# A change to a kernel

A Trainium2 kernel in raw Bass. Each change is traced through the code before it is run; then its result is given, and at the end why.

## The inputs

From the reference program:

~~~python
D_MODEL = 1024
BATCH = 1
SEQ = 512
DEPTH = 2
N_MIXERS = 2
N_NSA_LAYERS = (DEPTH + N_MIXERS - 1) // N_MIXERS
N_SSD_LAYERS = DEPTH // N_MIXERS
NSA_HEADS = 16
NSA_HEAD_DIM = 64
NSA_KV_GROUPS = 4
NSA_HEADS_PER_GROUP = NSA_HEADS // NSA_KV_GROUPS
COMP_BLOCK = 32
COMP_STRIDE = 16
COMP_HIDDEN = 256
SEL_BLOCK = 64
N_SELECT = 16
N_LOCAL_BLOCKS = 2
WINDOW = 512
N_BRANCHES = 3
WIN_Q_BLOCK = 128
SEL_Q_BLOCK = 16
NSA_Q_DIM = NSA_HEADS * NSA_HEAD_DIM
NSA_KV_DIM = NSA_KV_GROUPS * NSA_HEAD_DIM
NSA_PROJ_DIM = NSA_Q_DIM + 2 * N_BRANCHES * NSA_KV_DIM + NSA_HEADS * N_BRANCHES
SSD_EXPAND = 2
SSD_D_INNER = SSD_EXPAND * D_MODEL
SSD_HEAD_DIM = 64
SSD_HEADS = SSD_D_INNER // SSD_HEAD_DIM
SSD_GROUPS = 4
SSD_STATE = 128
SSD_CONV = 4
SSD_CHUNK = 128
SSD_CONV_DIM = SSD_D_INNER + 2 * SSD_GROUPS * SSD_STATE
SSD_PROJ_DIM = SSD_D_INNER + SSD_CONV_DIM + SSD_HEADS
FFN_HIDDEN = 2816
FFN_CONV = 3
RMS_EPS = 1e-6
NEG_INF = -1e30
SEL_FORCE = 1e9
DEPTH_2 = 1
CHUNK = 64
def setup_inputs(seed=0):
    out = dict(first_inputs(seed))
    for name, value in second_inputs(seed + 1).items():
        if name != "x":
            out[name + "_2"] = value
    return out
def setup_inputs(seed=0):
    import zlib
    import numpy as np
    out = dict(_drawn_inputs(seed))
    spreads = {}
    factors = {'ssd_conv_b': 3.601, 'ssd_d': 3.685, 'ada_b_2': 3.679, 'norm_gains_2': 8.0}
    for name, (base, spread) in spreads.items():
        noise = np.random.default_rng([zlib.crc32(name.encode()), seed]).standard_normal(out[name].shape)
        drawn = base * np.exp(spread * noise) if base else spread * noise
        out[name] = __import__('jax').numpy.asarray(drawn.astype(out[name].dtype))
    for name, factor in factors.items():
        out[name] = (out[name] * factor).astype(out[name].dtype)
    return out
~~~

## The kernel

This version passes the check below. Parts that the changes do not touch are left out, as marked.

~~~python
from contextlib import ExitStack
import numpy as np
import concourse.bass as bass
from concourse import mybir
F32 = mybir.dt.float32
F32R = mybir.dt.float32r
ALU = mybir.AluOpType
ACT = mybir.ActivationFunctionType
AX = mybir.AxisListType
P = 128
S = 512
NT = S // P
# ... lines 13 to 17 left out
HD = 64
NQ = 8
NC = (S - 32) // 16 + 1
SH = 32
CH = 24
DT_AT = CH
NZ = 16
# ... lines 25 to 32 left out
OUT_BANKS = {"CONV_OUT": (0, 1, 6, 7, 0, 1, 2, 3), "SSD_OUT": (7, 3, 6, 1, 0, 1, 2, 3)}
# ... lines 34 to 42 left out
PHASES = [
    ("NSA_IN", 21, WHOLE, LEAD), ("NSA_OUT", 8, WHOLE, LEAD), ("UP1", 44, WHOLE, LEAD), ("DOWN1", 8, THIRDS, 1),
    ("SSD_IN", 41, WHOLE, LEAD), ("SSD_OUT", 8, HALVES, LEAD), ("UP2", 44, WHOLE, LEAD), ("DOWN2", 8, THIRDS, 1),
    ("CONV_IN", 24, WHOLE, LEAD), ("CONV_OUT", 8, WHOLE, LEAD), ("UP3", 44, WHOLE, LEAD), ("DOWN3", 8, THIRDS, 1),
]
START, TILES, PARTS, FIRST = {}, {}, {}, {}
# ... lines 49 to 55 left out
SEAMS = ["NSA_OUT", "DOWN1", "SSD_OUT", "DOWN2", "CONV_OUT", "DOWN3"]
_at8 = _at22 = 0
for _name, _n, _parts, _lead in PHASES:
    START[_name], TILES[_name], PARTS[_name], FIRST[_name] = len(PANELS), _n, _parts, _lead
# ... lines 60 to 72 left out
PAIR0 = {name: START[name] + c for name, c in CLASSIC.items()}
# ... lines 74 to 80 left out
UNIT_PLACE = {"A11": (0, 0, 4), "S21": (1, 0, 8), "A12": (0, 4, 4), "S34": (2, 0, 8), "A22": (3, 0, 4)}
# ... lines 82 to 134 left out
OPERANDS = [("NSA_IN", 8), ("NSA_OUT", 8), ("UP1", 16), ("DOWN1", KF), ("SSD_IN", 16), ("SSD_OUT", NZ),
# ... lines 136 to 141 left out
EV, MV = {}, {}
# ... lines 143 to 167 left out
MADE = {"CONV_IN": 2 * KF + NZ, "UP3": 2 * KF + NZ + 3 * KD}
# ... lines 169 to 172 left out
PARAMS = [("gains", 64), ("gains2", 32), ("ssd_w", CH * 4), ("ssd_b", CH), ("ffn_w", 2 * 44 * 3), ("ffn_b", 2 * 44),
          ("dskip", NZ), ("norm_w", NZ), ("c", KD), ("ada_b", 48), ("w2", 256), ("cw", 8 * 3)]
# ... lines 175 to 223 left out
    def wait(self, value=None):
        self.eng.wait_ge(self.sem, self.n + self.off if value is None else value)
def build(nc, w8, w22, xT, params, heads, w_cmp, w_ada, out):
    with ExitStack() as ctx:
# ... lines 228 to 248 left out
        tmp = sb("tmp", [P, 2, S])
# ... lines 250 to 296 left out
        gt = sb("gt", [P, S], F32, where["tmp"])
        w_gate = sb("w_gate", [P, KD, 64], F32, at(120.25))
        sel2 = sb("sel2", [P, 48], F32, at(122.5))
        hg = sb("hg", [P, 2, 4, 32], F32, where["tmp"] + 2048)
# ... lines 301 to 304 left out
        zb = sb("zb", [P, NZ, S], F32, at(80))
        yhi = sb("yhi", [P, NZ, S], F32R, at(48))
        ylo = sb("ylo", [P, NZ, S], F32R, at(16))
        xdt = sb("xdt", [P, SH, HD], F32, at(0))
        xdec = sb("xdec", [P, SH, HD], F32, at(8))
        state = sb("state", [P, SH, HD], F32, at(16))
        btoks = [sb("btok0", [P, 4, P], F32, where["tmp"]), sb("btok1", [P, 4, P], F32, at(24))]
# ... lines 312 to 351 left out
        silu_, rise = tmp[:, 0, :], tmp[:, 1, :]
        cum_rows = nc.dram_tensor("cum_rows", (NT, SH, P), F32, kind="Internal").ap()
        exp_rows = nc.dram_tensor("exp_rows", (NT, SH, P), F32, kind="Internal").ap()
        bank = [ctx.enter_context(nc.psum_tensor(f"bank{k}", [P, 512], F32)) for k in range(8)]
# ... lines 356 to 366 left out
        s_pe = sem("panels_multiplied")
# ... lines 368 to 439 left out
        s_xdec = sem("x_decayed")
# ... lines 441 to 452 left out
        s_y = sem("y_made")
        s_gq = sem("group_squares_made")
        s_gs = sem("group_sums_made")
        s_gn = sem("group_norm_steps")
        s_gr = sem("group_roots_made")
        s_gb = sem("group_rstd_spread")
        s_yk = sem("y_kept")
# ... lines 460 to 464 left out
        s_tlo = sem("operand_sums_lo")
        s_wsum = sem("weight_sums_made")
        s_uhi = sem("pair_units_hi_made")
        s_ulo = sem("pair_units_lo_made")
        s_prod = sem("pair_products_made")
        s_seed = sem("first_products_copied")
        s_u2 = sem("second_sums_kept")
        s_u3 = sem("third_sums_kept")
        s_c22 = sem("corner_tails_added")
        s_c12 = sem("gate_tails_added")
        s_hh = sem("hidden_heads_made")
        def col(name, k=0, rows=P):
            c = COL[name] + k
            return par[0:rows, c:c + 1]
        block = ctx.enter_context(nc.Block())
        def segs(U):
            if U // 2 == 1:
                return xbuf[U][:, :]
# ... lines 483 to 488 stand in the diff
            return bank[(4, 0)[G % 2]]
        def turn_bank(n):
            return bank[4 + n % 2]
        def quarter(x, s):
            t, qt = step_of(s)
            return x[:, t, qt * P:(qt + 1) * P]
        def out_slice(qt):
            return bank[6][:, qt * P:(qt + 1) * P]
        def out_done(eng, s):
            if s % 4 == 3:
                eng.wait_ge(s_xt, XT["NSA_OUT"] + s // 4 + 1)
            else:
                eng.wait_ge(s_ol, 3 * (s // 4) + s % 4 + 1)
        def turn_bank_free(eng, n):
            if n >= 2 and USERS[n - 2] == "turn":
                eng.wait_ge(s_tk, turns_to(n - 1))
            elif n >= 2:
# ... lines 506 to 537 left out
        def hid_hi_free(eng, k):
            if k < 4:
                eng.wait_ge(s_pe, made(PAIR0["UP3"] - 1))
# ... lines 541 to 550 left out
        def _(sp):
# ... lines 552 to 577 left out
            def row_of(rows, U):
                return rows[U // 8, 4 * (U % 8):4 * (U % 8) + 4, :].rearrange("h t -> (h t)")\
                    .unsqueeze(0).to_broadcast([P, S])
            def spread_row(U):
                if U >= 4:
                    sp.wait_ge(s_rl, U - 3)
                sp.dma_start(rowb[U % 4][:, :], row_of(cum_rows, U)).then_inc(s_row[U % 4], 16)
            def spread_exp_row(U):
                sp.wait_ge(s_y, U - 3)
                sp.dma_start(xbuf[U % 4][:, :], row_of(exp_rows, U)).then_inc(s_xrow[U % 4], 16)
            def scan_rows(first, last):
                for U in range(first, last):
                    if U < 8 * NT:
                        spread_row(U)
                    if U == 10:
                        sp.wait_ge(s_cv, 40)
                    if U >= 10:
                        spread_exp_row(U - 2)
# ... lines 596 to 606 left out
            scan_at = START["SSD_OUT"]
            for g in range(RAWS, TOTAL):
                load(g)
                if g == START["SSD_IN"] + 8:
                    sp.wait_ge(s_pe, START["SSD_IN"])
# ... lines 612 to 621 left out
                for half, name in enumerate(("DOWN1", "DOWN2")):
                    k = g - START[name] - 7
                    if 0 <= k < 16:
                        sp.wait_ge(s_pe, START[name])
# ... lines 626 to 639 left out
        def _(pool):
# ... lines 641 to 662 left out
            def add_update(name, half, js=range(KD)):
                for j in js:
                    pool.wait_ge(s_add, RES[name] + KD * half + j + 1)
                    hs = cols_of(half)
                    pool.tensor_tensor(h[:, j, hs], tmp[:, j % 2, hs], h[:, j, hs], ALU.add).then_inc(s_h, 1)
# ... lines 668 to 678 left out
                        pool.wait_ge(s_raw[RAW_OF[g]], 16 * (RAW_NTH[g] + 1))
                    if n:
                        pool.wait_ge(s_ulo, unit_made(name, n - 1, "S21"))
                    pool.tensor_tensor(s1, a2[:, 0:S], a2[:, S:2 * S], ALU.add).then_inc(s_wsum, 1)
                    pool.wait_ge(s_wsum, sums_done(name, n, 1))
                    pool.tensor_tensor(s2, s1, a1[:, 0:S], ALU.subtract).then_inc(s_wsum, 1)
                    if n:
                        pool.wait_ge(s_ulo, unit_made(name, n - 1, "S34"))
                    pool.tensor_tensor(s3, a1[:, 0:S], a2[:, 0:S], ALU.subtract).then_inc(s_wsum, 1)
                    pool.wait_ge(s_wsum, sums_done(name, n, 2))
                    pool.tensor_tensor(s4, a1[:, S:2 * S], s2, ALU.subtract).then_inc(s_wsum, 1)
            def decay_state(G):
                c, hs = G // 4, slice(8 * (G % 4), 8 * (G % 4) + 8)
                pool.wait_ge(s_y, 2 * G + 2)
                pool.wait_ge(s_stk, G - 4 + 1)
                pool.tensor_tensor(state[:, hs, :], state[:, hs, :],
                                   acs[:, 2, c, hs].unsqueeze(2).to_broadcast([P, 8, HD]),
                                   ALU.mult).then_inc(s_sm, 1)
# ... lines 697 to 707 stand in the diff
                for U in (2 * G, 2 * G + 1) if c else ():
                    pool.wait_ge(s_xrow[U % 4], 16 * ((U - 8) // 4 + 1))
                    b = xbuf[U % 4][:, :].rearrange("p (a l) -> p a l", a=4)
                    pool.tensor_tensor(b, b, cv[:, 4 + g, c * P:(c + 1) * P].unsqueeze(1).to_broadcast([P, 4, P]),
# ... lines 712 to 717 stand in the diff
                add_update(name, HEAD)
                add_update(name, TAIL)
            weight_sums("UP3")
            add_update("DOWN3", HEAD)
            add_update("DOWN3", TAIL, range(0, KD, 2))
        @block.tensor
        def _(pe):
            def token_sums(to, src, half, first, last):
                for t in tiles_of(half):
                    mm = pe.matmul(to[:, t:t + 1], src[:, t * P:(t + 1) * P], ones[:, 0:1],
                                   start=first and t == tiles_of(half)[0], stop=last, skip_group_check=True)
                return mm
            def sums_before(q):
                pe.wait_ge(s_sq, SUMMED[q, None])
                if q:
                    pe.wait_ge(s_sqrt, NORM[q, None] - 1)
                token_sums(stat_ps, ssum, None, True, True).then_inc(s_stat, 1)
            def sums_after(q, half):
# ... lines 736 to 772 left out
            def pair_product(name, n, what, role):
                unit, at_ = P_WEIGHTS[what]
                place, k0, _ = UNIT_PLACE[unit]
# ... lines 776 to 822 left out
            def project_in(name, q, freed, between=(), in_head=(), third=None):
# ... lines 824 to 829 left out
                            pe.wait_ge(sem_, value)
                def lead(half, tiles, hooks=()):
                    for kb in range(KD):
                        pe.wait_ge(s_xt, XT[name] + KD * half + kb + 1)
                        for t in tiles:
                            if kb == 0 and half == HEAD:
                                tile_free(t)
                            mm = product(in_bank(t), panel(name, t), kb, kb, kb == KD - 1, xhi, xlo, cols_of(half))
                            if half == TAIL and kb == KD - 1:
                                mm.then_inc(s_pe, 1)
                        for (tile, block_), extra in hooks:
                            if (tile, block_) == (tiles[-1], kb):
                                extra()
                first = 4 if third else 3
                lead(HEAD, (0, 1, 2), in_head)
                if third:
                    lead(HEAD, (3,), third)
                lead(TAIL, (0, 1, 2))
# ... lines 848 to 855 stand in the diff
                        dt_tile(in_bank(t)).then_inc(s_pe, 1)
                        continue
                    for kb in range(KD):
                        if q is not None and t == first + 1 and kb == 2:
# ... lines 860 to 865 stand in the diff
                head, parts = FIRST[name], PARTS[name]
                def bank_of(t):
                    return bank[out_bank(name, t)]
                def tile_free(t):
                    for earlier in range(t):
                        if out_bank(name, earlier) == out_bank(name, t):
                            pe.wait_ge(s_m, MV[name] + earlier + 1)
                            return
                    for sem_, value in freed[t]:
                        pe.wait_ge(sem_, value)
                def block_of(t, p, kb, tok=slice(0, S)):
                    k = parts[p][0] + kb
                    return product(bank_of(t), panel(name, t, p), kb, k,
                                   k == parts[-1][0] + parts[-1][1] - 1, hi, lo, tok, t >= TILES[name] - HELD)
                def whole_part(t, p):
                    k = panel(name, t, p) - START[name]
                    pe.wait_ge(s_lo, made(panel(name, t, p)))
                    if p == 0:
# ... lines 884 to 888 left out
                    mm.then_inc(s_pe, 1)
                def lead_block(t, p, kb):
# ... lines 891 to 895 left out
                    if kb == parts[p][1] - 1:
                        mm.then_inc(s_pe, 1)
                off, nb = parts[0]
                for kb in range(nb):
                    if kb < skip or (only is not None and kb >= only):
                        continue
                    for block_, extra in between:
                        if block_ == kb:
                            extra()
# ... lines 905 to 926 left out
                for half in (HEAD, TAIL):
                    for t in held:
# ... lines 929 to 934 left out
                        for kb in range(parts[p][1]):
                            if half == TAIL:
# ... lines 937 to 940 left out
                                for at_block, extra in in_tail:
                                    if (t - held[0], kb) == at_block:
                                        extra()
                            mm = block_of(t, p, kb, cols_of(half))
                        mm.then_inc(s_half if half == HEAD else s_pe, 1)
            def step(fn, *args):
                return lambda: fn(*args)
            pe.wait_ge(s_const, 1)
            for c in range(3):
# ... lines 950 to 957 left out
                mm.then_inc(s_pe, 1)
            sums_before(Q_NSA_PRE)
            def whole(c, b, halfway=None):
# ... lines 961 to 965 left out
                mm.then_inc(s_pe, 1)
            whole(3, 3, spread)
            pe.wait_ge(s_rb, 1)
            for c in range(V_FIRST, V_FIRST + 4):
# ... lines 970 to 980 left out
                mm.then_inc(s_pe, 1)
# ... lines 982 to 1000 left out
            mm.then_inc(s_pe, 1)
# ... lines 1002 to 1086 left out
            def filler(i):
                for c, kb in FILLER.get(i, ()):
# ... lines 1089 to 1092 left out
                    if kb == KD - 1:
                        mm.then_inc(s_pe, 1)
# ... lines 1095 to 1120 left out
            def tail_norm(q, name):
                return [((2, 2), step(sums_after, q, TAIL)), ((2, 4), step(spread_after, q, TAIL, name))]
            project_in("UP1", Q_F1_PRE, out_banks_left("NSA_OUT"), in_head=tail_norm(Q_NSA_POST, "NSA_OUT"))
            project_out("DOWN1", hid_hi, hid_lo, Q_F1_POST, in_ring_left("UP1", "DOWN1"), ada=0)
            def dt_by_token():
                pe.wait_ge(s_ev, EV["SSD_IN"] + DT_AT + 1)
# ... lines 1127 to 1136 left out
            def cumulate():
# ... lines 1138 to 1151 left out
            def turn_x(G):
# ... lines 1153 to 1155 left out
                for k in range(4):
                    mm = pe.transpose(turned_x(G)[:, k * P:(k + 1) * P],
                                      cv[:, 8 + 4 * g + k, c * P:(c + 1) * P], ident[:, :])
                mm.then_inc(s_xtp, 1)
            def products_cb(G):
                c, g = G // 4, G % 4
                tok = slice(c * P, (c + 1) * P)
                if G:
                    pe.wait_ge(s_cbk, G)
                    pe.wait_ge(s_w, 2 * G)
                pe.matmul(bank[6][:, 0:P], cv[:, g, tok], cv[:, 4 + g, tok], start=True, stop=True)\
                    .then_inc(s_cb, 1)
            def outputs(G):
                c, g = G // 4, G % 4
                pe.wait_ge(s_xd, G + 1)
                if G >= 2:
                    pe.wait_ge(s_yk, G - 1)
                for v in range(2):
                    U = 2 * G + v
                    pe.wait_ge(s_w, U + 1)
                    if c:
                        pe.wait_ge(s_cx, U - 8 + 1)
                        pe.wait_ge(s_stk, 4 * (c - 1) + g + 1)
# ... lines 1179 to 1185 stand in the diff
                                           start=False, stop=True, skip_group_check=True)
                    mm.then_inc(s_y, 1)
            def states(G):
                c, g = G // 4, G % 4
                pe.wait_ge(s_xdec, G + 1)
                pe.wait_ge(s_bt, c + 1)
                if G:
                    pe.wait_ge(s_stk, G)
                pe.matmul(bank[7][:, :], btoks[c % 2][:, g, :],
                          xdec[:, 8 * g:8 * g + 8, :].rearrange("p h d -> p (h d)"),
                          start=True, stop=True).then_inc(s_st, 1)
            def group_sums(G):
                c, g = G // 4, G % 4
                pe.wait_ge(s_gq, G + 1)
                for r in range(4):
                    mm = pe.matmul(stat_ps[:, 4 * g + c:4 * g + c + 1], tmp[:, 1, r * P:(r + 1) * P], ones[:, 0:1],
                                   start=r == 0, stop=r == 3)
                mm.then_inc(s_gs, 1)
            def spread_group(g):
                for t in range(NT):
                    mm = pe.matmul(bank[g % 2][:, t * P:(t + 1) * P],
                                   gst[:, 2, 4 * g + t:4 * g + t + 1].to_broadcast([P, P]), ident[:, :],
                                   start=True, stop=True)
                mm.then_inc(s_gb, 1)
            def spread_ready(g):
                pe.wait_ge(s_gn, g + 1)
                if g >= 2:
                    pe.wait_ge(s_hid, KF + 4 * (g - 1))
                spread_group(g)
            def scan_ahead():
                pe.wait_ge(s_cv, 24)
                pe.wait_ge(s_ev, EV["SSD_IN"] + 39)
                turn_b(0)
                turn_x(0)
                products_cb(0)
# ... lines 1221 to 1237 stand in the diff
                if G == 0:
                    pe.wait_ge(s_ev, EV["UP2"])
                if G + 2 < 4 * NT:
                    if g == 2 and c + 1 < NT - 1:
                        turn_b(c + 1)
                    turn_x(G + 2)
                if c < NT - 1:
                    states(G)
                    products_cb(G + 2)
            def last_sums():
                group_sums(4 * NT - 1)
            scan_left = [[(s_stk, 4 * (NT - 1))], [(s_yk, 4 * NT - 1)], [], [], [], [], [(s_yk, 4 * NT)], []]
            project_out("SSD_OUT", yhi, ylo, Q_SSD_POST, scan_left,
                        between=[(1, step(group_sums, 4 * NT - 2)), (2, step(spread_ready, 1)),
                                 (3, step(spread_ready, 2)), (4, last_sums), (6, step(spread_ready, 3))])
            project_in("UP2", Q_F2_PRE, out_banks_left("SSD_OUT"), in_head=tail_norm(Q_SSD_POST, "SSD_OUT"))
            def shifted_seam(q, post, out_name, in_name, hi, lo, freed, ada=None):
                project_out(out_name, hi, lo, post, freed, ada=ada,
                            in_tail=[((2, 1 + 2 * j), step(sums_shifted, q, HEAD, j)) for j in range(4)]
                            + [((3, (1, 2, 4, 5)[j - 4]), step(sums_shifted, q, HEAD, j)) for j in range(4, 8)])
# ... lines 1258 to 1262 left out
                project_in(in_name, None, out_banks_left(out_name),
                           in_head=[((2, 0), step(spread_after, post, TAIL, out_name))]
                           + [((2, 3 + j), step(sums_shifted, q, TAIL, j)) for j in range(5)],
                           third=[((3, j - 5), step(sums_shifted, q, TAIL, j)) for j in range(5, 8)]
# ... lines 1267 to 1278 left out
        def _(act):
            chain = Chain(act, s_act)
            def weight_hi(g):
# ... lines 1282 to 1292 left out
                elif g >= SLOTS:
                    act.wait_ge(s_pe, made(g - SLOTS))
# ... lines 1295 to 1306 left out
            def project_out(name, m, q):
# ... lines 1308 to 1310 left out
                for g in range(START[name], held_panel(name, TILES[name] - HELD)):
                    t, p = PLACE[g]
                    if p == last_part(name):
                        act.wait_ge(s_pe, made(g))
# ... lines 1315 to 1328 left out
            def take_tail(name, m, k):
                t = TILES[name] - HELD + k
                act.wait_ge(s_pe, made(held_panel(name, t)))
# ... lines 1332 to 1358 left out
            def ffn_up(name, layer, hidden_before, q):
                st, ev = START[name], EV[name]
                def first_tap(c):
                    k = layer * 44 + c
                    act.wait_ge(s_ev, ev + c + 1)
                    act.activation(tmp[:, c % 2, :], upad[:, c % 2, 2:2 + S], ACT.Identity,
                                   scale=col("ffn_w", 3 * k + 2), bias=col("ffn_b", k)).then_inc(s_tap, 1)
                def post(c):
                    t = c // 2
                    if c % 2 == 0:
                        act.wait_ge(s_cg, layer * KF + t + 1)
                        act.activation(sg[:, :], tmp[:, 0, :], ACT.Silu).then_inc(s_sg, 1)
# ... lines 1371 to 1373 left out
                weight_hi(st + SLOTS + 1)
                stats_root(q)
                weight_hi(st + SLOTS + 2)
                stats_keep(q)
                first_tap(0)
                for c in range(1, 44):
                    if c > 2:
                        weight_hi(st + c + SLOTS)
# ... lines 1382 to 1490 left out
                    exps(i + 2, (2, 3))
                if i >= 0 and after_step(i) is not None:
                    compressed_exps(after_step(i))
                if i - 1 in PANEL_ENDS:
                    weight_hi(PANEL_ENDS[i - 1] + SLOTS)
            project_out("NSA_OUT", m_alt, Q_NSA_POST)
            plain_seam("NSA_OUT", m_alt, Q_NSA_POST, lambda j: col("gains", 16 + j), KD - 1)
            ffn_up("UP1", 0, 0, Q_F1_PRE)
            project_out("DOWN1", m_x, Q_F1_POST)
            plain_seam("DOWN1", m_x, Q_F1_POST, lambda j: col("gains", 32 + j), 2 * (KD - 1))
            st = START["SSD_IN"]
            def ssd_tap(c):
                act.wait_ge(s_ev, EV["SSD_IN"] + c + 1)
                if c > 1:
                    act.wait_ge(s_cv, c - 1)
                act.activation(cacc[:, c % 2, :], spad[:, 3:3 + S], ACT.Identity,
                               scale=col("ssd_w", 4 * c + 3), bias=col("ssd_b", c)).then_inc(s_tap, 1)
# ... lines 1508 to 1513 stand in the diff
                    dst = cv[:, c, :]
                act.activation(dst, cacc[:, c % 2, :], ACT.Silu).then_inc(s_cv, 1)
            def softplus(part):
                if part == 0:
                    act.wait_ge(s_dt, 1)
                    act.activation(dw[:, 1, :, :], dw[:, 0, :, :], ACT.Abs).then_inc(s_dta, 1)
                    act.wait_ge(s_dta, 1)
                    act.activation(dw[:, 1, :, :], dw[:, 1, :, :], ACT.Exp, scale=-1.0).then_inc(s_dta, 1)
                    act.activation(hpar[:, 2, :], hpar[:, 1, :], ACT.Exp).then_inc(s_dta, 1)
                elif part == 2:
                    act.wait_ge(s_dt, 2)
                    act.activation(dw[:, 3, :, :], dw[:, 2, :, :], ACT.Ln).then_inc(s_dta, 1)
            def segment_exps(G):
                c, g = G // 4, G % 4
                if G == 1:
                    act.wait_ge(s_stored, 32)
                elif G == 2:
                    act.wait_ge(s_pe, START["SSD_OUT"])
                for U in (2 * G, 2 * G + 1):
                    act.wait_ge(s_row[U % 4], 16 * (U // 4 + 1))
                    if G == 3:
                        act.wait_ge(s_y, U - 5)
                    elif G > 3:
                        act.wait_ge(s_y, U - 3)
                    for k in range(4):
                        hd = 4 * (U % 8) + k
                        ins = act.activation(segs(U)[:, k * P:(k + 1) * P], rowb[U % 4][:, k * P:(k + 1) * P],
                                             ACT.Relu, scale=-1.0, bias=acs[:, 0, c, hd:hd + 1])
                    ins.then_inc(s_rl, 1)
                for U in (2 * G, 2 * G + 1):
                    act.wait_ge(s_rl, U + 1)
                    act.activation(segs(U), segs(U), ACT.Exp, scale=-1.0).then_inc(s_ee, 1)
# ... lines 1546 to 1551 left out
            def first_exps():
# ... lines 1553 to 1555 left out
                weight_hi(st + 39 + SLOTS)
# ... lines 1557 to 1560 left out
            weight_hi(st + SLOTS + 1)
            stats_root(Q_SSD_PRE)
            weight_hi(st + SLOTS + 2)
            stats_keep(Q_SSD_PRE)
            ssd_tap(0)
            for c in range(1, 41):
                if c == 2:
                    weight_hi(st + c + 1 + SLOTS)
                if 3 < c < 39:
                    weight_hi(st + c + SLOTS)
                if c < DT_AT:
                    ssd_tap(c)
                    ssd_silu(c - 1)
                elif c == DT_AT:
                    ssd_silu(c - 1)
                else:
                    ssd_silu(c)
                    softplus(c - DT_AT - 3)
                    if c == 38:
                        first_exps()
            def group_square(G):
                c, g = G // 4, G % 4
                act.wait_ge(s_yk, G + 1)
                if G:
                    act.wait_ge(s_gs, G)
                act.activation(tmp[:, 1, :].rearrange("p (r l) -> p r l", r=4),
                               zb[:, 4 * g:4 * g + 4, c * P:(c + 1) * P], ACT.Square).then_inc(s_gq, 1)
            def group_roots(g):
                act.wait_ge(s_gs, 4 * (NT - 1) + g + 1)
                act.activation(gst[:, 1, 4 * g:4 * g + 4], stat_ps[:, 4 * g:4 * g + 4], ACT.Sqrt,
                               scale=1.0 / (4 * P), bias=eps).then_inc(s_gr, 1)
            for G in range(4 * NT):
                c, g = G // 4, G % 4
# ... lines 1594 to 1606 stand in the diff
                    group_roots(2)
                if j == 4:
                    group_square(4 * NT - 1)
                if j == 6:
                    group_roots(3)
                if j == 8:
                    weight_hi(st + 40 + SLOTS)
                act.wait_ge(s_hid, KF + j + 1)
                act.activation(yhi[:, j, :], zb[:, j, :], ACT.Copy).then_inc(s_xh, 1)
            project_out("SSD_OUT", m_x, Q_SSD_POST)
            plain_seam("SSD_OUT", m_x, Q_SSD_POST, lambda j: col("gains", 48 + j), 3 * (KD - 1))
            ffn_up("UP2", 1, KF + NZ, Q_F2_PRE)
            project_out("DOWN2", m_x, Q_F2_POST)
            def shifted_seam(before, name, m, post, q, shift, scaled_x):
                def squares(half, js):
                    for j in js:
                        act.wait_ge(s_h, RES[before] + KD * half + j + 1)
                        if j >= 2:
# ... lines 1625 to 1651 left out
            shifted_seam("DOWN2", "CONV_IN", m_x, Q_F2_POST, Q_CONV_PRE, 0, lambda j: tmp[:, j % 2, :])
            st = START["CONV_IN"]
            for c in range(24):
                weight_hi(st + c + SLOTS)
# ... lines 1656 to 1661 left out
            def unit_hi(name, n, unit):
# ... lines 1663 to 1675 left out
                else:
                    act.wait_ge(s_pe, made(PAIR0[name] - SLOTS + place))
# ... lines 1678 to 1715 left out
            for c in range(CLASSIC["UP3"]):
                if c % 2 == 0:
                    act.wait_ge(s_pe, made(START["UP3"] + c))
# ... lines 1719 to 1721 left out
                if c < CLASSIC["UP3"] - SLOTS:
                    weight_hi(START["UP3"] + c + SLOTS)
# ... lines 1724 to 1750 left out
            weight_hi(START["DOWN3"])
            hidden_hi(8)
            weight_hi(START["DOWN3"] + 1)
# ... lines 1754 to 1756 left out
            for k in range(11, KF):
                hidden_hi(k)
                if k == 13:
                    weight_hi(START["DOWN3"] + 2)
                if k == 17:
                    weight_hi(START["DOWN3"] + 3)
# ... lines 1763 to 1767 left out
        def _(dve):
# ... lines 1769 to 1793 left out
            def scaled_update(before, m, q, post_gain, half, j):
# ... lines 1795 to 1799 left out
                dve.scalar_tensor_tensor(out=tmp[:, j % 2, tok], in0=m[:, j, tok], scalar=post_gain(j),
# ... lines 1801 to 1816 left out
            def plain_seam(before, m, q, post_gain, name, pre_gain, squared, added):
# ... lines 1818 to 1821 left out
                first = START[name]
# ... lines 1823 to 1884 left out
            def add_square(m, t, half, last):
# ... lines 1886 to 1891 left out
                chain(dve.tensor_tensor(tmp[:, 0, tok], mt, mt, ALU.mult))
                chain.wait()
                ins = dve.tensor_tensor(ssum[:, tok], ssum[:, tok], tmp[:, 0, tok], ALU.add)
# ... lines 1895 to 1898 left out
            def project_out(name, m, q, ada=None):
                for g in range(START[name], held_panel(name, TILES[name] - HELD)):
                    t, p = PLACE[g]
                    k = g - START[name]
# ... lines 1903 to 1914 left out
            def ffn_up(name, layer, xt_at, tile_at, q):
                st, ev = START[name], EV[name]
# ... lines 1917 to 1921 left out
                def evacuate(c):
                    dve.wait_ge(s_pe, st + c + 1)
                    dve.tensor_tensor(upad[:, c % 2, 2:2 + S], in_bank(c)[:, :], rstd_b[:, :], ALU.mult)\
                        .then_inc(s_ev, 1)
                def convolve(c):
# ... lines 1927 to 1929 left out
                    chain(dve.scalar_tensor_tensor(out=tmp[:, v, :], in0=upad[:, v, 1:1 + S],
                                                   scalar=col("ffn_w", 3 * k + 1),
                                                   in1=tmp[:, v, :], op0=ALU.mult, op1=ALU.add))
                    chain.wait()
                    ins = dve.scalar_tensor_tensor(out=tmp[:, v, :], in0=upad[:, v, 0:S],
                                                   scalar=col("ffn_w", 3 * k),
                                                   in1=tmp[:, v, :], op0=ALU.mult, op1=ALU.add)
# ... lines 1937 to 1940 left out
                    else:
# ... lines 1942 to 1944 left out
                        dve.tensor_tensor(hid[:, :], sg[:, :], tmp[:, 1, :], ALU.mult).then_inc(s_hid, 1)
                weight_lo(st + SLOTS + 1)
                stats(q)
                weight_lo(st + SLOTS + 2)
# ... lines 1949 to 1953 left out
                for c in range(2, 44):
                    evacuate(c)
                    if c > 2:
                        weight_lo(st + c + SLOTS)
# ... lines 1958 to 1982 left out
            def nsa_take(c, b):
                dve.wait_ge(s_pe, c + 1)
# ... lines 1985 to 2011 left out
            dve.wait_ge(s_pe, GATES)
# ... lines 2013 to 2129 left out
            st, ev = START["SSD_IN"], EV["SSD_IN"]
# ... lines 2131 to 2133 left out
            def ssd_evacuate(c):
                dve.wait_ge(s_pe, st + c + 1)
                if c > DT_AT:
                    dve.wait_ge(s_cv, max(DT_AT, c - 2))
# ... lines 2138 to 2169 left out
                    dve.wait_ge(s_dt, 3)
                    dve.wait_ge(s_dta, 4)
                    chain(dve.tensor_tensor(dw[:, 3, :, :], dw[:, 3, :, :], dw[:, 4, :, :], ALU.mult))
                    chain(dve.tensor_scalar(dw[:, 2, :, :], dw[:, 2, :, :], 1.0, None, ALU.is_equal))
                    chain.wait()
                    dve.tensor_tensor(dw[:, 2, :, :], dw[:, 2, :, :], dw[:, 1, :, :], ALU.mult).then_inc(s_dt, 1)
                    dve.wait_ge(s_dt, 4)
                    dve.tensor_tensor(dw[:, 3, :, :], dw[:, 3, :, :], dw[:, 2, :, :], ALU.add).then_inc(s_dt, 1)
                    dve.wait_ge(s_dt, 5)
                    dve.scalar_tensor_tensor(out=dtk[:, :, 0, :], in0=dw[:, 0, :, :], scalar=0.0, in1=dw[:, 3, :, :],
                                             op0=ALU.max, op1=ALU.add).then_inc(s_dt, 1)
                    dve.tensor_scalar(hpar[:, 3, :], hpar[:, 2, :], -1.0, None, ALU.mult).then_inc(s_dt, 1)
                    dve.wait_ge(s_dt, 7)
                    dve.tensor_tensor(dtk[:, :, 1, :], dtk[:, :, 0, :],
                                      hpar[:, 3, :].unsqueeze(1).to_broadcast([P, NT, SH]), ALU.mult).then_inc(s_dtk, 1)
            def x_dt(G):
                c, k = G // 4, G % 4
                dve.wait_ge(s_xtp, G + 1 + min(c + 1, NT - 1))
# ... lines 2188 to 2194 stand in the diff
                dve.wait_ge(s_cb, G + 1)
                dve.tensor_tensor(masked_cb(G), bank[6][:, 0:P], usum[:, :], ALU.mult).then_inc(s_cbk, 1)
            def weights(G):
                dve.wait_ge(s_cbk, G + 1)
                for v in range(2):
                    U = 2 * G + v
                    dve.wait_ge(s_ee, U + 1)
                    b = segs(U).rearrange("p (a l) -> p a l", a=4)
                    dve.tensor_tensor(b, b, masked_cb(G).unsqueeze(1).to_broadcast([P, 4, P]), ALU.mult)\
                        .then_inc(s_w, 1)
            def gated(G):
                c, g = G // 4, G % 4
                tok = slice(c * P, (c + 1) * P)
                dve.wait_ge(s_y, 2 * G + 2)
                for r in range(4):
                    y_ = y_bank(G)[:, r * P:(r + 1) * P]
                    chain(dve.scalar_tensor_tensor(
                        out=y_, in0=cv[:, 8 + 4 * g + r, tok], scalar=col("dskip", 4 * g + r), in1=y_,
                        op0=ALU.mult, op1=ALU.add))
                chain.wait()
                dve.tensor_tensor(zb[:, 4 * g:4 * g + 4, tok], zb[:, 4 * g:4 * g + 4, tok],
                                  y_bank(G)[:, :].rearrange("p (r l) -> p r l", r=4), ALU.mult).then_inc(s_yk, 1)
            def keep_state(G):
                c, g = G // 4, G % 4
                dve.wait_ge(s_st, G + 1)
                hs = slice(8 * g, 8 * g + 8)
                pr = bank[7][:, :].rearrange("p (h d) -> p h d", h=8)
                if c == 0:
                    dve.tensor_copy(state[:, hs, :], pr).then_inc(s_stk, 1)
                else:
                    dve.wait_ge(s_sm, G - 4 + 1)
                    dve.tensor_tensor(state[:, hs, :], state[:, hs, :], pr, ALU.add).then_inc(s_stk, 1)
            weight_lo(st + SLOTS + 1)
            stats(Q_SSD_PRE)
            weight_lo(st + SLOTS + 2)
            dve.wait_ge(s_rb, KEPT[Q_SSD_PRE])
            for c in range(41):
                if c == DT_AT + 12:
                    dve.wait_ge(s_ac, 1)
                    dve.tensor_copy(cum_t[:, :, :].rearrange("h c t -> h (c t)"), bank[5][0:SH, :])\
                        .then_inc(s_rows, 1)
                if c == DT_AT + 14:
                    dve.wait_ge(s_ac, 2)
                    sums = bank[5][:, 0:2 * NT * SH].rearrange("p (a c h) -> p a c h", a=2, c=NT)
                    chain(dve.tensor_copy(acs[:, 0, :, :], sums[:, 0, :, :]))
                    chain(dve.tensor_copy(acs[:, 2, :, :], sums[:, 1, :, :]))
                    chain.wait()
                    dve.tensor_tensor(acs[:, 1, :, :], acs[:, 2, :, :], acs[:, 0, :, :], ALU.subtract)\
                        .then_inc(s_acv, 1)
                if c == DT_AT:
                    dve.wait_ge(s_pe, st + c + 1)
                    dve.tensor_tensor(dsum[:, :], in_bank(c)[:, :], rstd_b[:, :], ALU.mult).then_inc(s_ev, 1)
# ... lines 2247 to 2254 stand in the diff
                    weights(0)
                if c == 2:
                    weight_lo(st + c + 1 + SLOTS)
                if 3 < c < 40:
                    weight_lo(st + c + SLOTS)
                if c < DT_AT:
# ... lines 2261 to 2269 stand in the diff
                dve.wait_ge(s_gr, g + 1)
                dve.reciprocal(gst[:, 2, cols], gst[:, 1, cols]).then_inc(s_gn, 1)
            for G in range(4 * NT - 1):
                c, g = G // 4, G % 4
                if 0 <= G - 1 < 4:
                    keep_state(G - 1)
                if 2 <= G + 1 < 4 * NT:
                    weights(G + 1)
                if 4 <= G - 1 < 4 * (NT - 1):
                    keep_state(G - 1)
                if G == 3:
                    dve.wait_ge(s_cv, 40)
                if G == 4 * NT - 2:
                    inverse_roots(0)
                gated(G)
                if G + 2 < 4 * NT:
                    x_dt(G + 2)
                    causal_cb(G + 2)
            def y_lo(j):
                dve.wait_ge(s_xh, XT["SSD_OUT"] + j + 1)
                dve.tensor_tensor(ylo[:, j, :], zb[:, j, :], yhi[:, j, :].bitcast(F32), ALU.subtract)\
                    .then_inc(s_xt, 1)
            for j in range(NZ):
# ... lines 2293 to 2301 left out
                if j == 9:
                    weight_lo(st + 40 + SLOTS)
                dve.wait_ge(s_gb, g + 1)
                dve.scalar_tensor_tensor(out=zb[:, j, :], in0=zb[:, j, :], scalar=col("norm_w", j),
# ... lines 2306 to 2309 left out
            y_lo(NZ - 1)
            project_out("SSD_OUT", m_x, Q_SSD_POST)
            plain_seam("SSD_OUT", m_x, Q_SSD_POST, lambda j: col("gains", 40 + j), "UP2",
# ... lines 2313 to 2317 left out
            def shifted_seam(before, m, post, post_gain, name, q, f, scaled_x, ring=True):
# ... lines 2319 to 2336 left out
                first = START[name]
# ... lines 2338 to 2366 left out
            shifted_seam("DOWN2", m_x, Q_F2_POST, lambda j: col("gains", 56 + j), "CONV_IN", Q_CONV_PRE, 0,
                         lambda j: tmp[:, j % 2, :])
            chain(dve.memset(cpad[:, 0:2], 0.0))
            chain.wait()
            st, ev = START["CONV_IN"], EV["CONV_IN"]
# ... lines 2372 to 2375 left out
            for c in range(24):
                dve.wait_ge(s_pe, st + c + 1)
# ... lines 2378 to 2401 left out
                weight_lo(st + c + SLOTS)
# ... lines 2403 to 2406 left out
            st, ev = START["UP3"], EV["UP3"]
# ... lines 2408 to 2467 left out
            for c in range(CLASSIC["UP3"]):
# ... lines 2469 to 2471 left out
                else:
                    dve.wait_ge(s_pe, made(st + c))
# ... lines 2474 to 2476 left out
                if c < CLASSIC["UP3"] - SLOTS:
                    weight_lo(st + c + SLOTS)
# ... lines 2479 to 2508 left out
            weight_lo(START["DOWN3"])
# ... lines 2510 to 2512 left out
            weight_lo(START["DOWN3"] + 1)
# ... lines 2514 to 2516 left out
            for k in range(11, KF):
                hidden_lo(k)
                if k == 13:
                    weight_lo(START["DOWN3"] + 2)
                if k == 17:
                    weight_lo(START["DOWN3"] + 3)
# ... lines 2523 to 2531 left out
            for j in range(KD):
# ... lines 2533 to 2536 left out
                bufs = tmp[:, j % 2, tok]
# ... lines 2538 to 2542 left out
def pack(inputs):
# ... lines 2544 to 2566 left out
    di = NZ * P
# ... lines 2568 to 2603 left out
def kernel(**inputs):
# ... lines 2605 to 2608 left out
    for name, a in pack(inputs).items():
        arrays[name] = np.ascontiguousarray(a)
        args.append(nc.dram_tensor(name, arrays[name].shape, F32, kind="ExternalInput").ap())
# ... lines 2612 to 2615 left out
~~~

## The check

Each version is built for the chip and then run in the instruction-level simulator with its race detector on. The run must end, and the outputs must be finite and agree with the reference within bounds. A version can fail by a data race, a semaphore race, a deadlock, NaN or inf, wrong values, a read of memory that it has not written, or a refusal by the build. The simulator fills memory that was never written with NaN and refuses most reads of bytes that still belong to an earlier tile.

## Change 1, to the kernel above

~~~diff
--- before.py
+++ after.py
@@ -483,6 +483,10 @@
             return (ebuf if U // 2 % 2 == 0 and U >= 2 else sqr)[:, U % 2, :]
         def y_bank(G):
             return bank[3 - G % 2]
+        def x_dt_of(G):
+            if G < 2:
+                return zb[:, NZ - 2 + G, :].rearrange("p (h d) -> p h d", h=8)
+            return xdt[:, 8 * (G % 4):8 * (G % 4) + 8, :]
         def masked_cb(G):
             return bank[6][:, (1 + G % 2) * P:(2 + G % 2) * P]
         def turned_x(G):
@@ -697,11 +701,20 @@
             def decay_x(G):
                 c, hs = G // 4, slice(8 * (G % 4), 8 * (G % 4) + 8)
                 pool.wait_ge(s_xd, G + 1)
+                if G == 0:
+                    pool.wait_ge(s_pe, START["SSD_OUT"])
                 if c:
                     pool.wait_ge(s_st, G - 4 + 1)
-                pool.tensor_tensor(xdec[:, hs, :], xdt[:, hs, :],
+                pool.tensor_tensor(xdec[:, hs, :], x_dt_of(G),
                                    acs[:, 1, c, hs].unsqueeze(2).to_broadcast([P, 8, HD]),
                                    ALU.mult).then_inc(s_xdec, 1)
+            def first_square(G):
+                z = zb[:, 4 * G:4 * G + 4, 0:P]
+                pool.wait_ge(s_yk, G + 1)
+                if G:
+                    pool.wait_ge(s_gs, G)
+                pool.tensor_tensor(tmp[:, 1, :].rearrange("p (r l) -> p r l", r=4), z, z, ALU.mult)\
+                    .then_inc(s_gq, 1)
             pool.wait_ge(s_dec, 1)
             for G in range(4 * NT):
                 c, g = G // 4, G % 4
@@ -712,6 +725,8 @@
                                        ALU.mult).then_inc(s_cx, 1)
                 if G < 4 * (NT - 1):
                     decay_x(G)
+                if 0 <= G - 1 < 3:
+                    first_square(G - 1)
                 if 4 <= G - 1 < 4 * (NT - 1):
                     decay_state(G - 1)
             for name in ("SSD_OUT", "DOWN2", "CONV_OUT"):
@@ -848,8 +863,8 @@
                 if third:
                     lead(TAIL, (3,))
                 for t in range(first, CLASSIC.get(name, TILES[name])):
-                    for (tile, _), extra in between:
-                        if tile == t:
+                    for (tile, block_), extra in between:
+                        if (tile, block_) == (t, 0):
                             extra()
                     tile_free(t)
                     if panel(name, t) == DT_PANEL:
@@ -860,6 +875,9 @@
                             sums_before(q)
                         if q is not None and t == first + 1 and kb == KD - 1:
                             spread(q, None)
+                        for (tile, block_), extra in between:
+                            if kb and (tile, block_) == (t, kb):
+                                extra()
                         mm = product(in_bank(t), panel(name, t), kb, kb, kb == KD - 1, xhi, xlo)
                     mm.then_inc(s_pe, 1)
             def project_out(name, hi, lo, q, freed, skip=0, only=None, ada=None, between=(), in_tail=()):
@@ -1179,7 +1197,7 @@
                     for k in range(4):
                         hd = 8 * g + 4 * v + k
                         o = y_bank(G)[(hd % 2) * HD:(hd % 2 + 1) * HD, (hd // 2 % 4) * P:(hd // 2 % 4 + 1) * P]
-                        mm = pe.matmul(o, xdt[:, hd, :], segs(U)[:, k * P:(k + 1) * P],
+                        mm = pe.matmul(o, x_dt_of(G)[:, 4 * v + k, :], segs(U)[:, k * P:(k + 1) * P],
                                        start=True, stop=c == 0, skip_group_check=True)
                         if c:
                             mm = pe.matmul(o, state[:, hd, :], xbuf[U % 4][:, k * P:(k + 1) * P],
@@ -1221,17 +1239,16 @@
                 turn_x(1)
             project_in("SSD_IN", Q_SSD_PRE, modulated_kept, in_head=tail_norm(Q_F1_POST, "DOWN1"),
                        between=[((DT_AT + 2, 0), dt_by_token), ((DT_AT + 11, 0), cumulate_rows),
-                                ((DT_AT + 13, 0), cumulate), ((40, 0), scan_ahead)])
-            products_cb(1)
+                                ((DT_AT + 13, 0), cumulate), ((40, 0), scan_ahead), ((40, 5), step(products_cb, 1))])
             for G in range(4 * NT):
                 c, g = G // 4, G % 4
                 if G >= 2:
                     if G == 2:
                         pe.wait_ge(s_acv, 1)
+                    group_sums(G - 2)
                     if G == 4 * NT - 1:
                         pe.wait_ge(s_xd, 4 * NT)
                         spread_ready(0)
-                    group_sums(G - 2)
                 if c == NT - 1 and G + 1 < 4 * NT and g in (1, 2):
                     products_cb(G + 1)
                 outputs(G)
@@ -1508,6 +1525,9 @@
             def ssd_silu(c):
                 if c > DT_AT:
                     act.wait_ge(s_ev, EV["SSD_IN"] + c + 1)
+                    if c >= 39:
+                        act.wait_ge(s_y, 2 * (c - 39) + 2)
+                        act.wait_ge(s_xdec, c - 39 + 1)
                     dst = zb[:, c - DT_AT - 1, :]
                 else:
                     act.wait_ge(s_cacc, c + 1)
@@ -1594,13 +1614,14 @@
                 if 3 <= G + 1 < 4 * NT:
                     segment_exps(G + 1)
                 if G == 4 * NT - 2:
+                    group_square(G - 1)
                     act.activation(small[:, 13:14], small[:, 12:13], ACT.Sqrt)
+                    act.wait_ge(s_gs, G)
                     group_roots(0)
+                    group_roots(1)
                 if g == 2 and c + 1 < NT - 1:
                     keep_b(c + 1)
-                if G == 4 * NT - 1:
-                    group_roots(1)
-                if G >= 1:
+                if G > 3 and G != 4 * NT - 2:
                     group_square(G - 1)
             for j in range(NZ):
                 if j == 2:
@@ -2188,7 +2209,7 @@
                 if c:
                     dve.wait_ge(s_y, 2 * (G - 4) + 2)
                     dve.wait_ge(s_xdec, G - 4 + 1)
-                dve.tensor_tensor(xdt[:, 8 * k:8 * k + 8, :], turned_x(G)[:, :].rearrange("p (h d) -> p h d", h=8),
+                dve.tensor_tensor(x_dt_of(G), turned_x(G)[:, :].rearrange("p (h d) -> p h d", h=8),
                                   dtk[:, c, 0, 8 * k:8 * k + 8].unsqueeze(2).to_broadcast([P, 8, HD]),
                                   ALU.mult).then_inc(s_xd, 1)
             def causal_cb(G):
@@ -2247,8 +2268,10 @@
                     weight_lo(st + c + SLOTS)
                     continue
                 if c == 40:
-                    dve.wait_ge(s_pe, st + c + 1)
                     x_dt(0)
+                    x_dt(1)
+                    causal_cb(1)
+                    weights(1)
                 ssd_evacuate(c)
                 if c == 39:
                     causal_cb(0)
@@ -2261,9 +2284,6 @@
                     ssd_convolve(c)
                 elif DT_AT + 3 <= c < DT_AT + 7:
                     softplus(c - DT_AT - 3)
-            causal_cb(1)
-            weights(1)
-            x_dt(1)
             dve.wait_ge(s_cv, 38)
             def inverse_roots(g):
                 cols = slice(4 * g, 4 * g + 4)
~~~

### Trace

1. Hunks in order.
- H1: `x_dt_of(G)` is `zb[:, 14 + G, :]` for G < 2, otherwise the `xdt` slice.
- H2: `decay_x` reads `x_dt_of`, and waits `s_pe >= START["SSD_OUT"]` at G = 0. New Pool `first_square` writes `tmp[:, 1, :]`, waits `s_yk`, `s_gs`, increments `s_gq`.
- H3: Pool calls `first_square(G - 1)` for G = 1, 2, 3.
- H4, H5: `between` hooks in `project_in` fire at (tile, kb).
- H6: `outputs` reads `x_dt_of`.
- H7: `products_cb(1)` moves to tile 40, kb 5. `group_sums(G - 2)` moves ahead of `spread_ready(0)` at G = 15.
- H8: `ssd_silu(39)` and `(40)` wait `s_y`, `s_xdec`.
- H9: ACT squares only groups 3 to 15; at G = 14 it runs square 13, a `s_gs` wait, roots 0 and 1.
- H10: `x_dt` writes `x_dt_of`.
- H11, H12: the `s_pe` wait before `x_dt(0)` goes; `x_dt(1)`, `causal_cb(1)`, `weights(1)` move ahead of `ssd_evacuate(40)`.

2. Shape of the `zb` view: S = 512 = 8 × 64, so [P, 8, 64], as the `xdt` slice. `4 * v + k` runs 0 to 7. fp32 in SBUF, legal as a matmul operand and for Pool.

3. Owners of `zb[:, 14]` and `zb[:, 15]`. `ssd_silu(c)` writes `zb[:, c - 25]`, so c = 39 and 40. Readers of the borrowed data are `outputs(0/1)` (`s_y` 2, 4) and `decay_x(0/1)` (`s_xdec` 1, 2). H8 waits for exactly 2 and 1 at c = 39, 4 and 2 at c = 40. The overwrite is ordered. `zb` sits at `at(80)`; the first write to slots 14, 15 is now earlier, from `x_dt(0)` after `s_xtp`, behind `scan_ahead`'s `s_ev >= EV + 39`. Any aliases of that range are left out.

4. Do the H8 waits close a cycle? ACT stops at `ssd_silu(39)` until `outputs(0)` and `decay_x(0)`. `outputs(0)` needs `s_xd >= 1`, `s_w >= 2`, and PE past tile 40. Tile 40 contains `products_cb(1)`, which waits `s_cbk >= 1` and `s_w >= 2`: DVE's `causal_cb(0)` and `weights(0)` at c = 39. `weights(0)` needs `s_ee >= 2`, from `first_exps()` at c = 38, ahead of the block; its body is partly left out. DVE at c = 40 runs `weights(1)`, needing `s_ee >= 4`. The ACT loop issues `segment_exps` only from 3 in this hunk, and the earlier ones are in left-out lines; `first_exps` is the printed place ahead of `ssd_silu(39)`. `ssd_evacuate(40)` waits `s_cv >= 38`; silus 0 to 23 and 25 to 38 give 38, with no need of silu 39. `ssd_evacuate(39)` precedes on DVE. `decay_x(0)` waits the last SSD_IN tile. `decay_x(1)` precedes `first_square(0)` on Pool, so silu 40 is released. `outputs(1)` has G < 2 and needs no `group_sums`.

5. Weights for tile 40 and beyond: `weight_hi(st + 39 + SLOTS)` is inside `first_exps`, before the block. `outputs(2)` needs `segment_exps(2)`, also issued in left-out lines. PE at G = 2 runs `group_sums(0)` after `first_square(0)`, after `gated(0)`. DVE's `dve.wait_ge(s_cv, 38)` is met; `keep_state` is skipped at G = 0; `weights(2)` comes at G = 1, after `gated(0)`. No cycle in the printed lines.

6. Removed `s_pe` wait: it guarded `xdt` at `at(0)` against tile 40's reads. `x_dt(0/1)` now write `zb`. `xdec` at `at(8)` takes the wait on Pool. First `xdt` write is `x_dt(2)`, after `gated(0)` waited `s_y >= 2`, a PE increment behind all tile-40 matmuls; the Trainium skill, "TensorE: Matmul & The Clock Gate", states matmuls finish in program order. At G = 4, 5, `xdt` heads 0 to 15 are written for the first time and then read through `x_dt_of`; no reader of them precedes.

7. Bank 6 with `products_cb(1)` at kb 5: it writes columns 0:128 after `s_cbk >= 1` and `s_w >= 2`, so DVE's work on that bank for G = 0 is complete. `causal_cb(1)` waits `s_cb >= 2`. `in_bank` is left out; `scan_ahead` already writes bank 6 before tile 40 while DVE works there during tile 40, which indicates tile 40 is elsewhere. `turned_x(1)` is bank 0, read by `x_dt(1)` after `s_xtp >= 3` (turn_b 0, turn_x 0, turn_x 1), now during tile 40. `turn_x(1)` wrote bank 0 just before tile 40 and its reader formerly came after, so tile 40 cannot target bank 0. `x_dt(0)` reads bank 4 during tile 40; by the same reasoning tile 40 is not in bank 4.

8. `s_gq` with two incrementers. Pool gives 1, 2, 3; ACT's `group_square(3)` waits `s_gs >= 3`, and `group_sums(2)` waited `s_gq >= 3`, so increment 4 follows Pool's third. Each wait value has one source.

9. `tmp[:, 1, :]` under Pool. `first_square(G)` waits `s_gs >= G` for the previous PE read. `first_square(0)` waits only `s_yk >= 1`. Earlier users: `btok0` covers `tmp[:, 0]` only (2048 bytes); FFN and seam uses lie behind DVE's `gated(0)` chain. If `cacc` aliased `tmp[:, 1]`, silu 39 would read it unordered with Pool, and silu 39 reads `cacc[:, 1]`. Its placement is left out. Pool reads `zb[:, 0:12, 0:128]` after `s_yk`; silus 39 and 40 write slots 14, 15, disjoint.

10. `cacc` reuse: `ssd_evacuate(40)` waits `s_cv >= 38`, which covers silu 38, the reader of `cacc[:, 0]`. Silu 39 reads `cacc[:, 1]` late; nothing printed rewrites it under that name.

11. `gated(3)` reads `zb[:, 12:16]` after `s_cv >= 40`: all silus, unchanged.

12. Tail, G = 14. ACT runs square 13, waits `s_gs >= 14`, then reads `stat_ps` columns 0:8. PE's `group_sums(13)` now precedes `s_xd >= 16` and `spread_ready(0)` at G = 15. Cycle? `spread_ready(0)` needs `inverse_roots(0)`, which needs roots 0, which needs `group_sums(13)`, which needs square 13, which needs `gated(13)`. DVE calls `inverse_roots(0)` at G = 14, after `gated(13)`. PE reaches G = 15 after `outputs(14)`, needing `weights(14)` (DVE G = 13). DVE's `weights(15)` before `inverse_roots(0)` needs `segment_exps(15)`, issued first at ACT G = 14, and `s_cbk >= 16` from G = 13. It all resolves.

13. Stat bank collision. Next PE write is `group_sums(14)`, needing square 14, which ACT issues at G = 15 after both roots. That square's increment follows the roots on ACT's in-order queue, the same arrangement as roots 1 before square 14 previously. `spread_ready(0)` writes bank 0 after `s_gn >= 1`, covering roots 0 but not roots 1; whether `stat_ps` shares bank 0 is left out, and `spread_group` overwriting all 512 columns of bank 0 excludes it. `turned_x(15)` in bank 0 is released by `s_xd >= 16`. The dummy Sqrt is unchanged.

14. No certain fault follows from the printed lines. The riskiest new access is the overwrite of `zb[:, 14:16]` by the late silus, closed by `act.wait_ge(s_y, 2 * (c - 39) + 2)` and the `s_xdec` wait. Residual risk: unseen aliases of `tmp[:, 1]` and `zb`, and the place of `segment_exps(1)`. The forecast is a pass.

Verdict before the run: it passes the check (chance of passing: 66 in 100).

### Result

The version passed the check. It also gave the right result on a Trainium2 chip.

## Why change 1 passed

A near version failed with a data race:

~~~text
PsumBankConflict: PSUM bank conflict (core 0): PE WRITE(bank5) and the earlier Activation READ(bank5) both use PSUM bank 5, partitions 0-31, and nothing orders them: the earlier instruction is Activation instruction #868 and engine PE is only synchronized with Activation instructions through #866.
Prior Instruction I-16482 : ACT Activation wait:S[group_sums_made]>=13 out=[dt.float32@gst_141_set+16:[[48, 128], [1, 4]]] in=[dt.float32@bank5_set:[[512, 128], [1, 4]], dt.float32@small_68_set+26:[[32, 128], [1, 1]], 0.001953125, 0] func=ActivationFunctionType.Sqrt  update:S[group_roots_made]++1
[cut]
~~~

From that version to this one:

~~~diff
--- before.py
+++ after.py
@@ -1617,9 +1617,9 @@
                     group_square(G - 1)
                     act.activation(small[:, 13:14], small[:, 12:13], ACT.Sqrt)
+                    act.wait_ge(s_gs, G)
                     group_roots(0)
+                    group_roots(1)
                 if g == 2 and c + 1 < NT - 1:
                     keep_b(c + 1)
-                if G == 4 * NT - 1:
-                    group_roots(1)
                 if G > 3 and G != 4 * NT - 2:
                     group_square(G - 1)
~~~

The tight place is the tail of the scan. At G = 14 the change moves `group_square(13)` ahead of `group_roots(0)`. Before it, the roots came first, so PE's `s_gq >= 14` in `group_sums(13)` also covered that read of `stat_ps`. Now that increment frees PE while the read is pending.

The near version shows this. Its Sqrt I-16482 reads bank 5 under `group_sums_made >= 13`, which is `4 * (NT - 1) + 0 + 1`: `group_roots(0)`, Activation #868. PE is synchronized only through #866, two earlier, which fits square 13 followed by the dummy Sqrt. The PE write is cut from the message. By the code it is `group_sums(13)`, the write that square 13 releases ahead of `spread_ready(0)`: column 7 against columns 0:4.

The rule comes from the Trainium skill, "PSUM — Partial Sum Buffer": two engines on one bank × quadrant collide even at disjoint columns, so the guard goes by bank. The message agrees. The near version on a chip is not run.

`act.wait_ge(s_gs, G)` holds the roots until sum 13 completes. The next write, `group_sums(14)`, waits for square 14, which follows both roots on ACT. By the code, the wait closes no cycle because `group_sums(G - 2)` now precedes `spread_ready(0)`. Moving `group_roots(1)` changes nothing: its own wait is also 14, and in both versions ACT issues it directly after `group_roots(0)` and before square 14. The added wait is therefore the only difference between the two runs.

The trace in hindsight. Steps 12 and 13 decided it: step 12 quotes the wait `s_gs >= 14`, and step 13 orders `group_sums(14)`. Neither states that this wait keeps `group_sums(13)` off the bank during roots 0, and step 14 ranked the `zb[:, 14:16]` overwrite as riskiest instead. The message places `stat_ps` in bank 5, settling step 13's doubt about bank 0. Steps 3, 4, 5, 7, 9 and 10 rested on left-out lines (aliases, `first_exps`, `segment_exps(1)` and `(2)`, `in_bank`, `cacc`); the pass shows no race or cycle there.

To carry over. When a semaphore increment is moved ahead of a PSUM read on the same engine, list the matmuls that the increment releases and check each against that read by bank, not by column. If a later wait is added to close it, check that the matmul it waits for is not queued behind something that needs the read.
